# A change to a kernel

A Trainium2 kernel in raw Bass for eight cores. Each change is traced through the code before it is run; then its result is given, and at the end why.

## The inputs

From the reference program:

~~~python
D_MODEL = 1024
BATCH = 8
SEQ = 2048
DEPTH = 1
DEC_BATCH = 128
DEC_SEQ = 8
PAST_LEN = 16384
CONV_W = 4
LRU_WIDTH = D_MODEL
LRU_BLOCKS = 8
LRU_BLOCK = LRU_WIDTH // LRU_BLOCKS
LRU_C = 8.0
GDN_HEADS = 8
GDN_DK = 128
GDN_DV = 128
GDN_KEY_W = GDN_HEADS * GDN_DK
GDN_VAL_W = GDN_HEADS * GDN_DV
GDN_QKV_W = 2 * GDN_KEY_W + GDN_VAL_W
GDN_CHUNK = 64
NORM_EPS = 1e-6
IN_SPLITS = (LRU_WIDTH, LRU_WIDTH, GDN_QKV_W, GDN_VAL_W, GDN_HEADS, GDN_HEADS, D_MODEL, D_MODEL)
IN_WIDTH = sum(IN_SPLITS)
def setup_inputs(seed: int = 0) -> dict:
    key = jax.random.key(seed)
    ks = jax.random.split(key, 24)
    f32 = jnp.float32
    nrm = lambda k, shape, s: jax.random.normal(k, shape, f32) * s
    a_u = jax.random.uniform(ks[14], (DEPTH, LRU_WIDTH), f32, 0.9, 0.999)
    dt = jnp.exp(jax.random.uniform(ks[17], (DEPTH, GDN_HEADS), f32, np.log(0.001), np.log(0.1)))
    return {
        "x_prompt": nrm(ks[0], (BATCH, SEQ, D_MODEL), 1.0),
        "x_sample": nrm(ks[1], (DEC_BATCH, DEC_SEQ, D_MODEL), 1.0),
        "state_lru_conv": nrm(ks[2], (DEPTH, DEC_BATCH, CONV_W - 1, LRU_WIDTH), 1.0),
        "state_lru_h": nrm(ks[3], (DEPTH, DEC_BATCH, LRU_WIDTH), 0.5),
        "state_gdn_conv": nrm(ks[4], (DEPTH, DEC_BATCH, CONV_W - 1, GDN_QKV_W), 1.0),
        "state_gdn_S": nrm(ks[5], (DEPTH, DEC_BATCH, GDN_HEADS, GDN_DK, GDN_DV), 0.1),
        "norm_pre": 1.0 + nrm(ks[6], (DEPTH, D_MODEL), 0.05),
        "norm_post": 1.0 + nrm(ks[7], (DEPTH, D_MODEL), 0.05),
        "w_in": nrm(ks[8], (DEPTH, D_MODEL, IN_WIDTH), D_MODEL ** -0.5),
        "lru_conv_w": nrm(ks[9], (DEPTH, CONV_W, LRU_WIDTH), CONV_W ** -0.5),
        "lru_conv_b": nrm(ks[10], (DEPTH, LRU_WIDTH), 0.02),
        "lru_wa": nrm(ks[11], (DEPTH, LRU_BLOCKS, LRU_BLOCK, LRU_BLOCK), LRU_BLOCK ** -0.5),
        "lru_ba": nrm(ks[12], (DEPTH, LRU_WIDTH), 0.02),
        "lru_wx": nrm(ks[13], (DEPTH, LRU_BLOCKS, LRU_BLOCK, LRU_BLOCK), LRU_BLOCK ** -0.5),
        "lru_bx": nrm(ks[15], (DEPTH, LRU_WIDTH), 0.02),
        "lru_a_logit": jnp.log(a_u) - jnp.log1p(-a_u),
        "gdn_conv_w": nrm(ks[16], (DEPTH, CONV_W, GDN_QKV_W), CONV_W ** -0.5),
        "gdn_A_log": jnp.log(jax.random.uniform(ks[18], (DEPTH, GDN_HEADS), f32, 1.0, 16.0)),
        "gdn_dt_bias": dt + jnp.log(-jnp.expm1(-dt)),
        "gdn_norm_w": 1.0 + nrm(ks[19], (DEPTH, GDN_DV), 0.05),
        "w_br_lru": nrm(ks[20], (DEPTH, LRU_WIDTH, D_MODEL), LRU_WIDTH ** -0.5),
        "w_br_gdn": nrm(ks[21], (DEPTH, GDN_VAL_W, D_MODEL), GDN_VAL_W ** -0.5),
        "w_out": nrm(ks[22], (DEPTH, D_MODEL, D_MODEL), D_MODEL ** -0.5),
    }
~~~

## The kernel

This version passes the check below. Parts that the changes do not touch are left out, as marked.

~~~python
import numpy as np
import concourse.bass as bass
import concourse.mybir as mybir
from concourse.bass_utils import run_bass_kernel_spmd
from contextlib import ExitStack
F32 = mybir.dt.float32
BF16 = mybir.dt.bfloat16
F32R = mybir.dt.float32r
AF = mybir.ActivationFunctionType
ALU = mybir.AluOpType
NCORES = 8
D = 1024
KC = 8
NT = 17
TT = NT * 128
EPS = 1e-6
NV = 169
V_NPRE, V_LCW, V_LCB, V_LBA, V_LBX, V_LAL, V_GCW, V_GNW = 0, 8, 40, 48, 56, 64, 72, 168
SEGS = [(0, 512), (512, 1024), (1024, 1536), (1536, 2048), (2048, 2176)]
# ... lines 20 to 25 left out
    def up(self, ins, by=1):
        ins.then_inc(self.sem, by)
        self.n += by
        return self.n
class Eng:
    def __init__(self, e, seen):
        self.e = e
        self.seen = seen
    def wait_ge(self, sig, value):
        if value > self.seen.get(sig, 0):
            self.e.wait_ge(sig.sem, sig.base + value)
            self.seen[sig] = value
def levels(k):
    return 7 if k % 5 < 4 else 3
def gdn_order():
    when = []
    def put(t, *task):
        when.append((t, len(when), task))
    starts, burst = [], []
    tp = tc = th = 0.0
    ends = [(0.0, 0.0)] * 3
    for k in range(20):
        full = k % 5 < 4
# ... lines 49 to 55 stand in the diff
        tp += 36.0 * f
        tc = starts[-1][1] + 1.2 * (len(half) - 1) + 2.4 * (2 * levels(k) + 1 if full else 7)
# ... lines 58 to 69 left out
    for k in range(20):
        s = k % 5
        full = s < 4
# ... lines 73 to 108 stand in the diff
            put(t, "tr", k, x)
# ... lines 110 to 169 left out
def lru_order():
    when = []
    def put(t, *task):
        when.append((t, len(when), task))
    at = [23.0 * (i // 5) + 5.2 * (i % 5) for i in range(42)]
    for i in range(40):
        g, s = i // 5, i % 5
        t, t1 = at[i], at[i + 1]
# ... lines 178 to 180 left out
        put(t1 + 1.8, "cv", g, s)
# ... lines 182 to 189 stand in the diff
    for g in range(8):
# ... lines 191 to 195 left out
        for h in range(2):
            put(t + 11.6 + 0.2 * h, "sq", g, h)
            put(t + 12.8 + 2.4 * h, "bm", g, h)
            put(t + 15.0 + 2.8 * h, "sc", g, h)
# ... lines 200 to 207 stand in the diff
        self.nc = bass.Bass("TRN2", target_bir_lowering=False)
        self.st = ExitStack()
        self.nsb = 0
        self.live, self.idle = [], []
        self.seen = {e: {} for e in ("pe", "act", "dve", "pool", "sp")}
    def sig(self, name):
        if self.idle:
            s = Sig(name, *self.idle.pop())
        else:
            s = Sig(name, self.st.enter_context(self.nc.semaphore(name)), 0)
        self.live.append(s)
        return s
    def dsig(self, name):
        return Sig(name, self.st.enter_context(self.nc.semaphore(name)), 0)
    def end_phase(self):
        self.idle += [(s.sem, s.base + s.n) for s in self.live]
        self.live = []
    def sb(self, ph, name, shape, dt=F32):
        self.nsb += 1
        return ph.enter_context(self.nc.sbuf_tensor("s%d_%s" % (self.nsb, name), shape, dt))
    def bank(self, i, a=0, b=512):
        return self.pst[i // 2][:, (i % 2) * 512 + a:(i % 2) * 512 + b]
    def bank16(self, i):
        return self.pst[i // 2][:, (i % 2) * 512:(i % 2) * 512 + 512].bitcast(BF16)
    def xsrc(self, i):
        return self.xp[i * 128:(i + 1) * 128, :] if i < 16 else self.xs
    def ydst(self, i):
        return self.yp[i * 128:(i + 1) * 128, :] if i < 16 else self.ys
    def build(self):
        nc, st = self.nc, self.st
        with st:
            self.io()
            self.pst = [st.enter_context(nc.psum_tensor("ps%d" % i, [128, 1024], F32)) for i in range(4)]
# ... lines 241 to 249 left out
            with ExitStack() as ph:
                self.phase_gdn(ph)
                self.end_phase()
# ... lines 253 to 262 stand in the diff
                self.end_phase()
# ... lines 264 to 273 left out
        self.vecs_d, self.npost_d = i("vecs", [128, NV]), i("npost", [1, D])
        self.alog_d, self.dtb_d = i("alog", [1, 8]), i("dtb", [1, 8])
        self.winr, self.wba_d = i("winr", [64, 128, KC, 128]), i("wba", [128, KC, 16])
        self.wa_d, self.wx_d = i("wa", [128, 8, 128]), i("wx", [128, 8, 128])
        self.wbl_d, self.wbg_d = i("wbl", [8, 128, KC, 128]), i("wbg", [8, 128, KC, 128])
        self.wout_d = i("wout", [128, KC, D])
        self.grow_d = [nc.dram_tensor("grow%d" % a, [48, TT], BF16, kind="Internal").ap() for a in range(2)]
        self.yp, self.ys = o("yp", [2048, D]), o("ys", [128, D])
        self.o_plc, self.o_plh = o("o_plc", [3, D]), o("o_plh", [1, D])
        self.o_pgc, self.o_pgs = o("o_pgc", [3, 3072]), o("o_pgs", [8, 128, 128])
        self.o_slc, self.o_slh = o("o_slc", [48, D]), o("o_slh", [16, D])
        self.o_sgc, self.o_sgs = o("o_sgc", [48, 3072]), o("o_sgs", [16, 8, 128, 128])
    def persistent(self):
        st, sb = self.st, self.sb
        self.vecs = sb(st, "vecs", [128, NV])
        self.idf, self.idb = sb(st, "idf", [128, 128]), sb(st, "idb", [128, 128], BF16)
        self.onesb = sb(st, "onesb", [128, 2], BF16)
        self.ustr, self.ustr_b = sb(st, "ustr", [128, 128]), sb(st, "ustrb", [128, 128])
        self.W = [[sb(st, "w%d_%d" % (j, hh), [128, KC, 128], BF16) for j in range(4)] for hh in range(2)]
        self.w_in = [[self.dsig("w_in%d_%d" % (hh, j)) for j in range(4)] for hh in range(2)]
# ... lines 294 to 296 left out
        self.lcT, self.h0T, self.gcT = sb(st, "lcT", [128, 8, 48]), sb(st, "h0T", [128, 8, 16]), sb(st, "gcT", [128, 24, 51])
        self.xn, self.gdn_out = sb(st, "xn", [128, KC, TT], BF16), sb(st, "gdn_out", [128, KC, TT], BF16)
# ... lines 299 to 301 left out
        self.stg_lc, self.stg_lh = sb(st, "stg_lc", [128, 8, 51]), sb(st, "stg_lh", [128, 8, 17])
    def load_w(self, e, hh, j, src):
        self.w_in[hh][j].up(e.dma_start(out=self.W[hh][j][:], in_=src), 16)
    def early(self, ph):
        sb = self.sb
# ... lines 307 to 311 left out
        nc, sb = self.nc, self.sb
# ... lines 313 to 319 left out
        stp, stc, dv, av = self.sig("state_psum"), self.sig("state_copied"), self.sig("const_dve"), self.sig("const_act")
        with nc.Block() as block:
            @block.sync
            def _(e):
                q = Eng(e, self.seen["sp"])
                loaded.up(e.dma_start(out=self.vecs[:], in_=self.vecs_d), 16)
                loaded.up(e.dma_start(out=alog[:], in_=self.alog_d.broadcast_to([128, 8])), 16)
                loaded.up(e.dma_start(out=self.dtb[:], in_=self.dtb_d.broadcast_to([128, 8])), 16)
                st_in.up(e.dma_start(out=tmp[:, 0:D], in_=self.slc), 16)
                st_in.up(e.dma_start(out=tmp[:, D:D + 3072], in_=self.sgc), 16)
                st_in.up(e.dma_start(out=tmp2[:], in_=self.slh), 16)
                q.wait_ge(loaded, 48)
# ... lines 332 to 361 left out
            def _(e):
                q = Eng(e, self.seen["pe"])
                q.wait_ge(masks, 1)
                blkp.up(e.matmul(self.bank(0, 0, 128), lhsT=selT[:], rhs=selT[:], start=True, stop=True))
                q.wait_ge(st_in, 48)
                for b in range(4):
                    for g in range(8):
                        c = (b * 8 + g) * 128
                        i = e.transpose(out=self.bank(1 + b, g * 48, g * 48 + 48), in_=tmp[:, c:c + 128], identity=self.idf[0:48, 0:48])
                    stp.up(i)
                for g in range(8):
                    i = e.transpose(out=self.bank(5, g * 16, g * 16 + 16), in_=tmp2[:, g * 128:(g + 1) * 128], identity=self.idf[0:16, 0:16])
                stp.up(i)
            @block.vector
            def _(e):
                q = Eng(e, self.seen["dve"])
                q.wait_ge(blkp, 1)
                blks.up(e.tensor_copy(out=blk[:], in_=self.bank(0, 0, 128)))
                q.wait_ge(loaded, 48)
                dv.up(e.tensor_scalar(out=self.hb[:], in0=self.vecs[:, V_LBA:V_LBA + 16], scalar1=0.5, scalar2=None, op0=ALU.mult))
                q.wait_ge(av, 3)
                dv.up(e.tensor_scalar(out=self.hc[:], in0=clru[:], scalar1=-4.0, scalar2=None, op0=ALU.mult))
                dv.up(e.tensor_scalar(out=self.negA[:], in0=alog[:], scalar1=-1.0, scalar2=None, op0=ALU.mult))
                for b in range(4):
                    q.wait_ge(stp, b + 1)
                    dst = self.lcT[:] if b == 0 else self.gcT[:, (b - 1) * 8:b * 8, 3:51]
                    stc.up(e.tensor_copy(out=dst, in_=self.bank(1 + b, 0, 384).rearrange("p (g s) -> p g s", s=48)))
                q.wait_ge(stp, 5)
                stc.up(e.tensor_scalar(out=self.h0T[:], in0=self.bank(5, 0, 128).rearrange("p (g s) -> p g s", s=16), scalar1=2.0, scalar2=None,
                                       op0=ALU.mult))
            @block.scalar
            def _(e):
                q = Eng(e, self.seen["act"])
                q.wait_ge(loaded, 48)
                av.up(e.activation(out=clru[:], in_=self.vecs[:, V_LAL:V_LAL + 8], func=AF.Exp, scale=-1.0))
                q.wait_ge(av, 1)
                av.up(e.activation(out=clru[:], in_=clru[:], func=AF.Ln, bias=1.0))
                q.wait_ge(av, 2)
                av.up(e.activation(out=alog[:], in_=alog[:], func=AF.Exp))
    def phase_a(self, ph):
        nc, sb = self.nc, self.sb
        NB = 4
        xt = [sb(ph, "xt%d" % i, [128, D]) for i in range(NB)]
        x16 = [sb(ph, "x16_%d" % i, [128, D], BF16) for i in range(NB)]
        junk, ss = sb(ph, "junk", [128, D], BF16), sb(ph, "ssA", [128, NT])
# ... lines 407 to 414 left out
        rs, av = self.sig("x_rstd"), self.sig("a_act")
# ... lines 416 to 420 left out
            def _(e):
                q = Eng(e, self.seen["sp"])
                for i in range(NT):
                    q.wait_ge(x16s, i - NB + 1)
                    xin[i % NB].up(e.dma_start(out=xt[i % NB][:], in_=self.xsrc(i)), 16)
                for a in range(2):
                    q.wait_ge(rcp, 3 * a + 3)
                    row_out.up(e.dma_start(out=self.grow_d[a], in_=gst[a][:]), 16)
                q.wait_ge(row_out, 32)
            @block.gpsimd
            def _(e):
                wba_in.up(e.dma_start(out=wba[:], in_=self.wba_d), 16)
                ones6.up(e.memset(g6[0][:, :, :, 0:3], 1.0))
                ones6.up(e.memset(g6[1][:, :, :, 3:6], 1.0))
# ... lines 435 to 534 left out
    def phase_gdn(self, ph):
        nc, sb, sig = self.nc, self.sb, self.sig
        order = gdn_order()
        V = self.vecs
        num, S, units, wides = {}, {}, [], []
        for task in order:
# ... lines 541 to 548 left out
            if nm in ("proj", "conv", "ssum", "dec", "ont"):
                wides.append(task)
        uidx = {u: i for i, u in enumerate(units)}
        wide = {task: i for i, task in enumerate(wides)}
# ... lines 553 to 559 stand in the diff
        zbuf = [sb(ph, "gzb%d" % i, [128, 516], F32R) for i in range(3)]
# ... lines 561 to 567 stand in the diff
        nlam = [sb(ph, "gnl%d" % i, [128, 4, 2]) for i in range(3)]
        kt, vr = ([sb(ph, "g%s%d" % (n, i), [128, 4, 128], BF16) for i in range(2)] for n in ("kt", "vr"))
        gD, gS = ([sb(ph, "g%s%d" % (n, i), [128, 4, 128]) for i in range(2)] for n in ("D", "S"))
        kg = [sb(ph, "gkg%d" % i, [128, 4, 128], BF16) for i in range(2)]
        py = [[sb(ph, "gpy%d_%d" % (j, i), [128, 4, 2, 128], BF16) for j in range(2)] for i in range(2)]
# ... lines 573 to 579 left out
        on, junk = sb(ph, "gon", [128, 4, 128], BF16), sb(ph, "gjk", [128, 2, 128], BF16)
# ... lines 581 to 588 left out
        v_q, v_s32, dv, av, lv_ = sig("gram_q"), sig("s32"), sig("gdn_dve"), sig("gdn_act"), sig("gdn_pool")
        def done(*task):
            return S[task[0]], num[task]
# ... lines 592 to 599 left out
        def ntok(k):
            return SEGS[seg(k)][1] - SEGS[seg(k)][0]
# ... lines 602 to 637 left out
        def wide_read(o):
            if o[0] == "proj":
                return zdone(*o[1:]) if o[3] < 3 else done("silu", *o[1:])
# ... lines 641 to 647 stand in the diff
        def wbank(task):
            return wide[task] % 2
# ... lines 650 to 658 left out
        def zcopy(q, task, copy, count):
# ... lines 660 to 662 left out
            q.wait_ge(*done("proj", k, hh, j))
            q.wait_ge(S["conv"], ci - 2)
# ... lines 665 to 675 left out
        with nc.Block() as block:
# ... lines 677 to 702 left out
            def _(e):
# ... lines 704 to 710 left out
                for task in order:
# ... lines 712 to 726 left out
                    elif nm == "hs":
# ... lines 728 to 730 left out
                        q.wait_ge(*done("zin", k, hh, j))
                        S[nm].up(e.tensor_copy(out=halo[:, hh * 3 + j, 0:3], in_=z[:, 512:515]))
                    elif nm == "sqr":
                        hh, j = task[2:]
                        c = kq[k % 3][:, 0:nb(k) if seg(k) < 4 else 1, hh, 1 - j, :]
                        q.wait_ge(*done("silu", k, hh, j))
                        if k >= 1:
                            q.wait_ge(*done("ssum", k - 1))
                        S[nm].up(e.tensor_tensor(out=v3(sqb[hh][j][:, 0:ntok(k)]), in0=c, in1=c, op=ALU.mult))
# ... lines 740 to 746 stand in the diff
                        S[nm].up(diag(k, hh, j))
                    elif nm == "lam":
                        c, h = ntok(k) // 128, heads(k)
                        q.wait_ge(*done("rs", k))
# ... lines 751 to 756 left out
                    elif nm == "lms":
# ... lines 758 to 760 left out
                        q.wait_ge(*done("lam", k))
                        d = lv_.up(e.tensor_tensor(out=b4(gS[x][:, 0:n, :]), in0=m4(usm, k), in1=bs(lam[k % 3], k, x), op=ALU.mult))
                        q.wait_ge(lv_, d)
                        q.wait_ge(*done("dexp", k, x))
# ... lines 765 to 988 left out
            @block.vector
            def _(e):
# ... lines 991 to 997 stand in the diff
                        q.wait_ge(*done("tr", k, x))
                        q.wait_ge(*done("rs", k))
                        S[nm].up(e.tensor_tensor(out=b4(vr[x][:, 0:n, :]), in0=b4(v3(self.bank16(half(x, 1))[:, 0:n * 128])), in1=bs(ir[k % 2], k, x), op=ALU.mult))
                    elif nm == "qa":
# ... lines 1002 to 1005 left out
                        q.wait_ge(*done("lms", k, x))
# ... lines 1007 to 1107 left out
            def _(e):
                q = Eng(e, self.seen["act"])
                for task in order:
# ... lines 1111 to 1113 left out
                    elif nm == "silu":
# ... lines 1115 to 1117 left out
                        if j == 3:
                            q.wait_ge(*done("proj", k, hh, j))
                            src, dst = self.bank(wbank(("proj", k, hh, j)), 0, n), self.gdn_out[:, heads(k) + hh, c0:c1]
                        else:
                            q.wait_ge(*done("conv", k, hh, j))
                            src = v3(self.bank(wbank(("conv", k, hh, j)), 0, n))
                            if j == 2:
                                if k >= 2:
                                    q.wait_ge(*done("tr", k - 2, 1 if seg(k - 2) < 4 else 0))
                                dst = vf[k % 2][:, 0:c, hh, :]
                            else:
                                if k >= 3:
                                    q.wait_ge(*chain_done(k - 3))
                                dst = kq[k % 3][:, 0:c, hh, 1 - j, :]
                        S[nm].up(e.activation(out=dst, in_=src, func=AF.Silu))
                    elif nm == "dexp":
                        x, n = task[2], nb(k)
                        q.wait_ge(*done("dec", k, x))
# ... lines 1136 to 1151 stand in the diff
                    elif nm == "ktc":
# ... lines 1153 to 1214 left out
    def phase_lru(self, ph):
        nc, sb, sig = self.nc, self.sb, self.sig
        order = lru_order()
        V, W, w_in = self.vecs, self.W, self.w_in
        num, S = {}, {}
# ... lines 1220 to 1227 left out
        xh = [sb(ph, "lxh%d" % i, [128, 512], BF16) for i in range(2)]
        xf = [sb(ph, "lxf%d" % i, [128, 512]) for i in range(2)]
# ... lines 1230 to 1234 left out
        dv, av, lv_, l_dg = sig("lru_dve"), sig("lru_act"), sig("lru_pool"), sig("lru_diag")
        def done(*task):
            return S[task[0]], num[task]
# ... lines 1238 to 1244 left out
        def ntok(s):
            return SEGS[s][1] - SEGS[s][0]
# ... lines 1247 to 1253 left out
        def slot(g, s):
            return num[("x", g, s)] - 1
# ... lines 1256 to 1275 left out
        with nc.Block() as block:
            @block.gpsimd
            def _(e):
# ... lines 1279 to 1283 left out
                for task in order:
                    nm, g, s = task
                    i2 = g % 2
                    if nm == "zi":
# ... lines 1288 to 1292 left out
                        elif s < 4:
                            q.wait_ge(*zc_done(i - 1))
# ... lines 1295 to 1313 stand in the diff
                        if g > 0:
# ... lines 1315 to 1317 left out
                    elif nm == "bm":
# ... lines 1319 to 1321 left out
                        q.wait_ge(*done("b1", g, 1 if h == 0 else 4))
# ... lines 1323 to 1335 left out
            def _(e):
                q = Eng(e, self.seen["pe"])
                for task in order:
# ... lines 1339 to 1350 left out
                    elif nm == "cv":
# ... lines 1352 to 1357 left out
                        for t in range(4):
                            src = z[:, t:t + n] if s < 4 else z3(z)[:, :, t:t + 8]
                            dst = self.bank(4 + i % 2, 0, n) if s < 4 else s8(self.bank(4 + i % 2, 0, n))
                            ins = e.matmul(dst, lhsT=dg[g % 2][:, t, :], rhs=src, start=(t == 0), stop=(t == 3))
                        S[nm].up(ins)
                    elif nm == "ri":
                        i, n = slot(g, s), ntok(s)
                        q.wait_ge(w_in[1][0], 80)
                        q.wait_ge(w_in[1][1], 80)
                        q.wait_ge(*done("xh", g, s))
# ... lines 1368 to 1371 left out
            def _(e):
                q = Eng(e, self.seen["act"])
                for task in order:
                    nm, g, s = task
# ... lines 1376 to 1387 stand in the diff
                        ab_free(q, g, h)
                        av.up(e.activation(out=ab(g, h)[0][:, cols(s)], in_=self.bank(6, 0, n), func=AF.Tanh, scale=0.5, bias=self.hb[:, g:g + 1]))
                        q.wait_ge(S["b1"], i - 1)
# ... lines 1391 to 1407 left out
            def _(e):
                q = Eng(e, self.seen["dve"])
                for task in order:
                    nm, g, s = task
# ... lines 1412 to 1417 stand in the diff
                        q.wait_ge(*done("sl", g, s))
                        S[nm].up(e.scalar_tensor_tensor(out=t, in0=t, scalar=1.0, in1=self.bank(2 + i % 2, 0, n), op0=ALU.add, op1=ALU.mult))
                    elif nm == "b1":
                        i, n, h = slot(g, s), ntok(s), half(s)
                        q.wait_ge(*done("th", g, s))
                        q.wait_ge(*done("xf", g, s))
# ... lines 1424 to 1444 left out
                    elif nm == "ou":
                        h = s
                        w = 1024 + 128 * h
                        q.wait_ge(*done("sc", g, h))
# ... lines 1449 to 1491 stand in the diff
                for u, (c, s) in enumerate(units):
                    w = SEGS[s][1] - SEGS[s][0]
                    q.wait_ge(v_t, 2 * (u - 1))
# ... lines 1495 to 1500 stand in the diff
                for u, (c, s) in enumerate(units):
                    w = SEGS[s][1] - SEGS[s][0]
                    q.wait_ge(l_m, u - 1)
                    for j, (t, o) in enumerate(((s3, t1), (s4, t2))):
                        q.wait_ge(a_t, 2 * u + j + 1)
# ... lines 1506 to 1599 stand in the diff
        _NC_CACHE["nc"] = K().build()
# ... lines 1601 to 1603 left out
def kernel(x_prompt, x_sample, state_lru_conv, state_lru_h, state_gdn_conv, state_gdn_S,
# ... lines 1605 to 1608 left out
    winr = _f(wcat.reshape(KC, 128, 64, 128).transpose(2, 1, 0, 3))
# ... lines 1610 to 1614 left out
    wout = _f(np.asarray(w_out)[0].reshape(KC, 128, D).transpose(1, 0, 2))
# ... lines 1616 to 1648 left out
~~~

## The check

Each version is built for the chip and then run in the instruction-level simulator with its race detector on. The run must end, and the outputs must be finite and agree with the reference within bounds. A version can fail by a data race, a semaphore race, a deadlock, NaN or inf, wrong values, a read of memory that it has not written, or a refusal by the build. The simulator fills memory that was never written with NaN and refuses most reads of bytes that still belong to an earlier tile. The race detector takes semaphore waits and drains, with what follows from them, as order. Queue order serves between TensorE's matmuls and transposes, except in the row-tile case below; on another engine it does not order a compute instruction's write after an earlier compute instruction's read, whatever the distance. It also counts as data races, when nothing orders them, two engines on one PSUM bank and 32-partition quadrant, reads included; two matmuls from different row tiles of one tiling mode into one bank and quadrant; and two Pool instructions in which different Q7 cores both read or both write the same 16 partitions, the cores being counted from each operand's start partition. A wait on an engine's compute instruction covers its earlier compute instructions. Most reads of SBUF or PSUM bytes last written under another tensor's name are refused, padding included.

## Change 1, to the kernel above

~~~diff
--- before.py
+++ after.py
@@ -49,7 +49,7 @@
         half = (0, 1) if full else (0,)
         tp = max(tp, ends[-3][1] - 4.0)
         f = 1.0 if full else 0.55
-        burst.append(tp + 25.3 * f)
+        burst.append(tp + (28.2 if full else 16.2))
         tc = max(tc, tp + 36.0 * f, ends[-2][1] - (8.0 if k % 5 != 1 else 1.0))
         th = max(th, tc + 1.2 * (len(half) - 1) + 2.4 * (2 * levels(k) + 1 if full else 7))
         starts.append((tp, tc, th))
@@ -73,36 +73,40 @@
         f = 1.0 if full else 0.55
         tp, tc, th = starts[k]
         half = (0, 1) if full else (0,)
+        gap, late = (4.3, 2.1) if full else (2.4, 1.2)
         for n, (hh, j) in enumerate(((0, 1), (1, 1), (0, 0), (1, 0), (0, 2), (1, 2))):
-            t = 4.3 * n
-            put(tp + f * t, "proj", k, hh, j)
-            put(tp + f * (t - 1.0), "zin", k, hh, j)
-            put(tp + f * (t + 1.9), "zcd" if j == 0 else "zca", k, hh, j)
+            t = tp + gap * n
+            put(t, "proj", k, hh, j)
+            put(t - 0.6, "zin", k, hh, j)
+            put(t + 1.9 * f, "zcd" if j == 0 else "zca", k, hh, j)
             if s < 3:
-                put(tp + f * (t + 2.6), "hs", k, hh, j)
-            t += 6.4 if n < 5 else 5.4
-            put(tp + f * t, "conv", k, hh, j)
-            put(tp + f * (t + 1.1), "silu", k, hh, j)
+                put(t + 2.6, "hs", k, hh, j)
+            t += gap + (late if n < 5 else 0.0)
+            put(t, "conv", k, hh, j)
+            t += 1.2 if full else 0.6
+            put(t, "silu", k, hh, j)
             if j < 2:
-                put(tp + f * (t + 1.9), "sqr", k, hh, j)
+                put(t + 0.7, "sqr", k, hh, j)
         for hh in range(2):
-            t = 29.0 + 3.5 * hh
-            put(tp + f * t, "proj", k, hh, 3)
-            put(tp + f * (t + 2.0), "silu", k, hh, 3)
+            t = tp + (30.0 + 3.4 * hh if full else 17.4 + 1.2 * hh)
+            put(t, "proj", k, hh, 3)
+            put(t + (2.0 if full else 1.2), "silu", k, hh, 3)
         if s == 4:
             for n, (hh, j) in enumerate(((0, 1), (1, 1), (0, 0), (1, 0), (0, 2), (1, 2), (0, 3), (1, 3))):
-                if k < 19 or (hh, j) not in ((1, 2), (1, 3)):
-                    put(tp + f * (4.3 * n + 3.0 if j < 3 else 34.6 + hh), "wld", k // 5 + 1, hh, j)
+                put(tp + (2.4 * n + 2.0 if j < 3 else 19.5 + hh), "wld", k // 5 + 1, hh, j)
                 if j < 3 and k < 19:
-                    put(tp + f * (4.3 * n + 8.0), "dcv", k // 5 + 1, hh, j)
+                    put(tp + 2.4 * n + 4.6, "dcv", k // 5 + 1, hh, j)
+        t = tp + (24.9 if full else 13.7)
         put(tp, "rows", k)
-        put(tp + f * 24.6, "ssum", k)
-        put(tp + f * 25.5, "rs", k)
-        put(tp + f * 28.0, "lam", k)
+        put(t, "ssum", k)
+        put(t + 0.8, "ssc", k)
+        t = tp + (26.8 if full else 15.4)
         for x in half:
-            put(tp + f * (24.8 + 2.3 * x), "dec", k, x)
-            put(tp + f * (25.3 + 2.6 * x), "dexp", k, x)
-            put(tp + f * (29.0 + 2.6 * x), "lms", k, x)
+            put(t + 0.8 * x, "dec", k, x)
+            put(t + 1.4 + 1.4 * x, "dexp", k, x)
+            put(t + 4.0 + 2.6 * x, "lms", k, x)
+        put(t + 2.1, "rs", k)
+        put(t + 3.2, "lam", k)
         e = 2.4
         for x in half:
             t = tc + 1.2 * x
@@ -182,8 +186,8 @@
         put(t + 2.8 if s < 4 else t + 1.0, "gt", g, s)
         put(t + 4.7 if s < 4 else t + 1.9, "sl", g, s)
         put(t + 5.4 if s < 4 else t + 2.5, "gm", g, s)
-        put(t1 + 3.0, "xf", g, s)
-        put(t1 + 3.7, "xh", g, s)
+        put(t1 + 3.0, "xh", g, s)
+        put(t1 + 3.7, "xf", g, s)
         put(t1 + 4.9, "ri", g, s)
         put(t1 + 5.5, "th", g, s)
         put(t1 + 6.9, "b1", g, s)
@@ -200,8 +204,7 @@
             put(t + 17.5 + 4.1 * h, "ou", g, h)
         if g < 7:
             put(t - 13.0, "dl", g + 1, 0)
-        if g < 6:
-            put(t + 1.2, "wl", g + 2, 0)
+        put(t + 1.2, "wl", g + 2, 0)
     return [task for t, i, task in sorted(when)]
 class K:
     def __init__(self):
@@ -253,10 +256,6 @@
             self.lru_out = self.sb(st, "lru_out", [128, KC, TT], BF16)
             with ExitStack() as ph:
                 self.phase_lru(ph)
-                self.end_phase()
-            self.merged = self.sb(st, "merged", [128, KC, TT], BF16)
-            with ExitStack() as ph:
-                self.phase_merge(ph)
                 self.end_phase()
             with ExitStack() as ph:
                 self.phase_out(ph)
@@ -553,7 +552,8 @@
         reads = [task for task in order if task[0] in ("qc", "sc")]
         convs = [task[1:] for task in wides if task[0] == "conv"]
         W, w_in = self.W, self.w_in
-        lru_w = {(0, 0): self.winr[0], (0, 1): self.winr[1], (0, 2): self.winr[8], (0, 3): self.winr[9], (1, 0): self.wa_d, (1, 1): self.wx_d}
+        later = {(0, 0): self.winr[0], (0, 1): self.winr[1], (0, 2): self.winr[8], (0, 3): self.winr[9], (1, 0): self.wa_d, (1, 1): self.wx_d,
+                 (1, 2): self.winr[48], (1, 3): self.winr[56]}
         dg = [[sb(ph, "gdg%d_%d" % (j, hh), [128, 4, 128], F32R) for j in range(3)] for hh in range(2)]
         kq = [sb(ph, "gkq%d" % i, [128, 4, 2, 2, 128], BF16) for i in range(3)]
         vf = [sb(ph, "gvf%d" % i, [128, 4, 2, 128], BF16) for i in range(2)]
@@ -561,7 +561,8 @@
         halo = sb(ph, "ghalo", [128, 6, 4], F32R)
         sqb = [[sb(ph, "gsq%d_%d" % (hh, j), [128, 512], BF16) for j in range(2)] for hh in range(2)]
         row = [sb(ph, "grow%d" % i, [6, 2, 512], BF16) for i in range(2)]
-        lsum, rr = sb(ph, "glsum", [128, 4, 2]), sb(ph, "grr", [128, 4, 2])
+        sums = sb(ph, "gsum", [128, 16])
+        lsum, rr = (sums[:, 8 * a:8 * a + 8].rearrange("p (c h) -> p c h", h=2) for a in range(2))
         ir = [sb(ph, "gir%d" % i, [128, 4, 2]) for i in range(2)]
         qe = [sb(ph, "gqe%d" % i, [128, 4, 2]) for i in range(4)]
         lam = [sb(ph, "glam%d" % i, [128, 4, 2]) for i in range(3)]
@@ -641,7 +642,7 @@
             if o[0] == "conv":
                 return done("silu", *o[1:])
             if o[0] == "ssum":
-                return done("rs", *o[1:])
+                return done("ssc", *o[1:])
             if o[0] == "dec":
                 return done("dexp", *o[1:])
             return done("go", *o[1:])
@@ -740,7 +741,7 @@
                     elif nm == "wld":
                         hh, j = task[2:]
                         q.wait_ge(*done("proj", 5 * k - 1, hh, j))
-                        self.load_w(e, hh, j, lru_w[(hh, j)] if k == 4 else self.winr[16 + 8 * j + 2 * k + hh])
+                        self.load_w(e, hh, j, later[(hh, j)] if k == 4 else self.winr[16 + 8 * j + 2 * k + hh])
                     elif nm == "dcv":
                         hh, j = task[2:]
                         q.wait_ge(*done("conv", 5 * k - 1, hh, j))
@@ -991,7 +992,13 @@
                 q = Eng(e, self.seen["dve"])
                 for task in order:
                     nm, k = task[0], task[1]
-                    if nm == "zcd":
+                    if nm == "ssc":
+                        n = ntok(k) // 64
+                        q.wait_ge(*done("ssum", k))
+                        q.wait_ge(S["lam"], k)
+                        S[nm].up(e.tensor_copy(out=sums[:].rearrange("p (a n) -> p a n", a=2)[:, :, 0:n],
+                                               in_=self.bank(wbank(("ssum", k)), 0, 16).rearrange("p (a n) -> p a n", a=2)[:, :, 0:n]))
+                    elif nm == "zcd":
                         zcopy(q, task, lambda o, i: e.tensor_copy(out=o, in_=i), dv)
                     elif nm == "vrc":
                         x, n = task[2], nb(k)
@@ -1136,16 +1143,14 @@
                         q.wait_ge(*prior("qa", k, x))
                         S[nm].up(e.activation(out=gD[x][:, 0:n, :], in_=v3(self.bank(wbank(("dec", k, x)), 0, n * 128)), func=AF.Exp))
                     elif nm == "rs":
-                        c, b = ntok(k) // 128, wbank(("ssum", k))
-                        sv = self.bank(b, 0, 16).rearrange("p (a c h) -> p a c h", a=2, h=2)
-                        q.wait_ge(*done("ssum", k))
-                        q.wait_ge(S["lam"], k)
+                        c = ntok(k) // 128
+                        q.wait_ge(*done("ssc", k))
                         if k >= 2:
                             q.wait_ge(*done("vrc", k - 2, 1 if seg(k - 2) < 4 else 0))
                         if k >= 4:
                             q.wait_ge(*done("orr", k - 4, 1 if seg(k - 4) < 4 else 0))
-                        t = av.up(e.activation(out=lsum[:, 0:c, :], in_=sv[:, 0, 0:c, :], func=AF.Ln, bias=EPS))
-                        av.up(e.activation(out=qe[k % 4][:, 0:c, :], in_=sv[:, 1, 0:c, :], func=AF.Identity, scale=128.0 * EPS, bias=128.0 * EPS * EPS))
+                        av.up(e.activation(out=qe[k % 4][:, 0:c, :], in_=rr[:, 0:c, :], func=AF.Identity, scale=128.0 * EPS, bias=128.0 * EPS * EPS))
+                        t = av.up(e.activation(out=lsum[:, 0:c, :], in_=lsum[:, 0:c, :], func=AF.Ln, bias=EPS))
                         q.wait_ge(av, t)
                         av.up(e.activation(out=rr[:, 0:c, :], in_=lsum[:, 0:c, :], func=AF.Exp, scale=-1.0))
                         S[nm].up(e.activation(out=ir[k % 2][:, 0:c, :], in_=lsum[:, 0:c, :], func=AF.Exp, scale=0.5))
@@ -1295,19 +1300,14 @@
                             S[nm].up(e.tensor_copy(out=z[:, 0:3], in_=zb[(i - 1) % 3][:, 512:515]))
                         else:
                             S[nm].up(e.tensor_copy(out=z3(z)[:, :, 0:3], in_=self.lcT[:, g, :].rearrange("p (s i) -> p s i", i=3)))
-                    elif nm == "xh":
-                        i, n = slot(g, s), ntok(s)
-                        q.wait_ge(*done("xf", g, s))
-                        q.wait_ge(S["ri"], i - 1)
-                        S[nm].up(e.tensor_copy(out=xh[i % 2][:, 0:n], in_=xf[i % 2][:, 0:n]))
                     elif nm == "dl":
                         q.wait_ge(S["cv"], num[("cv", g - 2, 4)] if g >= 2 else 0)
                         diag(g)
                     elif nm == "wl":
                         q.wait_ge(*done("x", g - 2, 4))
-                        self.load_w(e, 0, i2, self.winr[g])
+                        self.load_w(e, 0, i2, self.winr[g] if g < 8 else (self.wbl_d[0], self.winr[49])[g - 8])
                         q.wait_ge(*done("gt", g - 2, 4))
-                        self.load_w(e, 0, 2 + i2, self.winr[8 + g])
+                        self.load_w(e, 0, 2 + i2, self.winr[8 + g] if g < 8 else (self.wbg_d[0], self.winr[57])[g - 8])
                     elif nm == "a2":
                         h = s
                         q.wait_ge(*done("ea", g, h))
@@ -1376,12 +1376,11 @@
                     i2 = g % 2
                     if nm == "za":
                         S[nm].up(zcopy(q, g, s, lambda o, i: e.copy(out=o, in_=i), av))
-                    elif nm == "xf":
+                    elif nm == "xh":
                         i, n = slot(g, s), ntok(s)
                         q.wait_ge(*done("cv", g, s))
-                        q.wait_ge(S["xh"], i - 1)
-                        q.wait_ge(S["b1"], i - 1)
-                        S[nm].up(e.activation(out=xf[i % 2][:, 0:n], in_=self.bank(4 + i % 2, 0, n), func=AF.Identity, bias=V[:, V_LCB + g:V_LCB + g + 1]))
+                        q.wait_ge(S["ri"], i - 1)
+                        S[nm].up(e.activation(out=xh[i % 2][:, 0:n], in_=self.bank(4 + i % 2, 0, n), func=AF.Identity, bias=V[:, V_LCB + g:V_LCB + g + 1]))
                     elif nm == "th":
                         i, n, h = slot(g, s), ntok(s), half(s)
                         q.wait_ge(*done("ri", g, s))
@@ -1412,6 +1411,12 @@
                     i2 = g % 2
                     if nm == "zd":
                         S[nm].up(zcopy(q, g, s, lambda o, i: e.tensor_copy(out=o, in_=i), dv))
+                    elif nm == "xf":
+                        i, n = slot(g, s), ntok(s)
+                        q.wait_ge(*done("xh", g, s))
+                        q.wait_ge(S["b1"], i - 1)
+                        S[nm].up(e.tensor_scalar(out=xf[i % 2][:, 0:n], in0=self.bank(4 + i % 2, 0, n), scalar1=V[:, V_LCB + g:V_LCB + g + 1], scalar2=None,
+                                                 op0=ALU.add))
                     elif nm == "gm":
                         i, n, h = num[task] - 1, ntok(s), half(s)
                         t = sg[i2][h][:, cols(s)]
@@ -1449,43 +1454,108 @@
                         q.wait_ge(*done("gm", g, 1 if h == 0 else 4))
                         S[nm].up(e.scalar_tensor_tensor(out=self.lru_out[:, g, 1024 * h:1024 * h + w], in0=mm[h][:], scalar=0.25, in1=sg[i2][h][:],
                                                         op0=ALU.mult, op1=ALU.mult))
-    def phase_merge(self, ph):
+    def phase_out(self, ph):
         nc, sb, sig = self.nc, self.sb, self.sig
-        wm = [[sb(ph, "mw%d_%d" % (i, j), [128, KC, 128], BF16) for j in range(4)] for i in range(2)]
+        NB = 4
+        merged = sb(ph, "merged", [128, KC, TT], BF16)
         s3, s4, t1, t2 = ([sb(ph, "m%s%d" % (n, i), [128, 512]) for i in range(2)] for n in ("s3", "s4", "t1", "t2"))
-        w_in = [[self.dsig("mw_in%d_%d" % (i, j)) for j in range(4)] for i in range(2)]
+        wout, npb = sb(ph, "wout16", [128, KC, D], BF16), sb(ph, "npb", [128, D])
+        ss, junk = sb(ph, "ssD", [128, NT]), t2[1]
+        W, w_in = self.W, self.w_in
+        place = [((1, 2, 4), (1, 3, 4), (0, 0, 8), (0, 2, 8)), ((0, 1, 8), (0, 3, 8), (1, 0, 5), (1, 1, 5))]
+        scr = self.xn[:].rearrange("p k t -> p (k t)").bitcast(F32)
+        yt = [scr[:, i * D:(i + 1) * D] for i in range(NB)]
+        xr = [scr[:, (NB + i) * D:(NB + i + 1) * D] for i in range(NB)]
+        scr2 = self.gdn_out[:].rearrange("p k t -> p (k t)").bitcast(F32)
+        olc, ogc, olh = scr2[0:102, 0:512], scr2[0:102, 512:2048], scr2[0:68, 2048:2304]
         p_m, a_t, v_t, l_m = sig("m_psum"), sig("m_tanh"), sig("m_prod"), sig("merged")
+        wo_in, np_in, xr_in = self.dsig("wout_in"), self.dsig("npost_in"), [self.dsig("xr_in%d" % i) for i in range(NB)]
+        p_st, a_st, st_out = sig("st_psum"), sig("st_rows"), self.dsig("st_out")
+        p_y, a_y, a_ss, v_y, l_y, y_out = sig("y_psum"), sig("y_copied"), sig("y_rstd"), sig("y_scaled"), sig("y_added"), [self.dsig("y_out%d" % i) for i in range(NB)]
+        av = sig("out_act")
         units = [(c, s) for c in range(8) for s in range(5)]
+        NU = len(units)
         src = [self.xn, self.xn, self.lru_out, self.gdn_out]
+        def weights(c, j):
+            hh, i, n = place[c % 2][j]
+            return W[hh][i], w_in[hh][i], 16 * (n + c // 2 + 1)
         with nc.Block() as block:
             @block.gpsimd
             def _(e):
                 q = Eng(e, self.seen["pool"])
-                def load(c):
-                    for j, d in enumerate((self.winr[48 + c], self.winr[56 + c], self.wbl_d[c], self.wbg_d[c])):
-                        w_in[c % 2][j].up(e.dma_start(out=wm[c % 2][j][:], in_=d), 16)
-                load(0)
-                load(1)
+                def load(c, which):
+                    for j in which:
+                        t, s, n = weights(c, j)
+                        s.up(e.dma_start(out=t[:], in_=(self.winr[48 + c], self.winr[56 + c], self.wbl_d[c], self.wbg_d[c])[j]), 16)
+                load(1, (2, 3))
                 for u, (c, s) in enumerate(units):
                     c0, c1 = SEGS[s]
                     if s == 0 and 1 <= c < 7:
                         q.wait_ge(p_m, 4 * u)
-                        load(c + 1)
+                        load(c + 1, range(4))
+                    if (c, s) == (2, 2):
+                        wo_in.up(e.dma_start(out=wout[:], in_=self.wout_d), 16)
                     q.wait_ge(v_t, 2 * u + 2)
-                    l_m.up(e.tensor_tensor(out=self.merged[:, c, c0:c1], in0=t1[u % 2][:, 0:c1 - c0], in1=t2[u % 2][:, 0:c1 - c0], op=ALU.add))
+                    l_m.up(e.tensor_tensor(out=merged[:, c, c0:c1], in0=t1[u % 2][:, 0:c1 - c0], in1=t2[u % 2][:, 0:c1 - c0], op=ALU.add))
+                for i in range(NT - 1):
+                    q.wait_ge(xr_in[i % NB], 16 * (i // NB + 1))
+                    q.wait_ge(v_y, i + 1)
+                    l_y.up(e.tensor_tensor(out=yt[i % NB], in0=yt[i % NB], in1=xr[i % NB], op=ALU.add))
+            @block.sync
+            def _(e):
+                q = Eng(e, self.seen["sp"])
+                def load(i):
+                    xr_in[i % NB].up(e.dma_start(out=xr[i % NB], in_=self.xsrc(i)), 16)
+                np_in.up(e.dma_start(out=npb[:], in_=self.npost_d.broadcast_to([128, D])), 16)
+                q.wait_ge(p_m, 4 * NU - 2)
+                for i in range(NB):
+                    load(i)
+                for i in range(NT):
+                    q.wait_ge(l_y, i + 1)
+                    y_out[i % NB].up(e.dma_start(out=self.ydst(i), in_=yt[i % NB]), 16)
+                    if i + NB < NT:
+                        load(i + NB)
+                for s in y_out:
+                    q.wait_ge(s, s.n)
             @block.tensor
             def _(e):
                 q = Eng(e, self.seen["pe"])
                 for u, (c, s) in enumerate(units):
                     c0, c1 = SEGS[s]
                     for j in range(4):
-                        q.wait_ge(w_in[c % 2][j], 16 * (c // 2 + 1))
+                        t, ws, n = weights(c, j)
+                        q.wait_ge(ws, n)
                         if u >= 2:
                             q.wait_ge(*((a_t, 2 * (u - 2) + j + 1) if j < 2 else (v_t, 2 * (u - 2) + j - 1)))
                         for k in range(KC):
-                            i = e.matmul(self.bank(2 * j + u % 2, 0, c1 - c0), lhsT=wm[c % 2][j][:, k, :], rhs=src[j][:, k, c0:c1],
+                            i = e.matmul(self.bank(2 * j + u % 2, 0, c1 - c0), lhsT=t[:, k, :], rhs=src[j][:, k, c0:c1],
                                          start=(k == 0), stop=(k == KC - 1))
                         p_m.up(i)
+                q.wait_ge(wo_in, 16)
+                q.wait_ge(a_t, 2 * NU)
+                for i in range(NT):
+                    q.wait_ge(l_m, NU - 4 + min(i // 4, 4))
+                    for hf in range(2):
+                        q.wait_ge(a_y, 2 * (i - 2) + hf + 1)
+                        for k in range(KC):
+                            ins = e.matmul(self.bank(2 * (i % 2) + hf), lhsT=merged[:, k, i * 128:(i + 1) * 128], rhs=wout[:, k, hf * 512:(hf + 1) * 512],
+                                           start=(k == 0), stop=(k == KC - 1))
+                        p_y.up(ins)
+                q.wait_ge(v_t, 2 * NU)
+                for b in range(3):
+                    for g in range(4):
+                        t = self.gcT[:, 8 * b + 2 * g:8 * b + 2 * g + 2, :].rearrange("p g s -> p (g s)")
+                        ins = e.transpose(out=self.bank(4 + b)[0:102, g * 128:(g + 1) * 128], in_=t, identity=self.idf[:])
+                    p_st.up(ins)
+                for g in range(4):
+                    t = self.stg_lc[:, 2 * g:2 * g + 2, :].rearrange("p g s -> p (g s)")
+                    ins = e.transpose(out=self.bank(7)[0:102, g * 128:(g + 1) * 128], in_=t, identity=self.idf[:])
+                p_st.up(ins)
+                q.wait_ge(a_st, 1)
+                for g in range(2):
+                    t = self.stg_lh[:, 4 * g:4 * g + 4, :].rearrange("p g s -> p (g s)")
+                    ins = e.transpose(out=self.bank(4)[0:68, g * 128:(g + 1) * 128], in_=t, identity=self.idf[:])
+                p_st.up(ins)
             @block.scalar
             def _(e):
                 q = Eng(e, self.seen["act"])
@@ -1495,6 +1565,44 @@
                     for j, t in enumerate((s3, s4)):
                         q.wait_ge(p_m, 4 * u + j + 1)
                         a_t.up(e.activation(out=t[u % 2][:, 0:w], in_=self.bank(2 * j + u % 2, 0, w), func=AF.Tanh, scale=0.5))
+                q.wait_ge(l_m, NU)
+                for i in range(NT):
+                    t, c = yt[i % NB], ss[:, i:i + 1]
+                    if i >= NB:
+                        q.wait_ge(y_out[i % NB], 16 * (i // NB))
+                    for hf in range(2):
+                        q.wait_ge(p_y, 2 * i + hf + 1)
+                        a_y.up(e.copy(out=t[:, hf * 512:(hf + 1) * 512], in_=self.bank(2 * (i % 2) + hf)))
+                    q.wait_ge(a_y, 2 * i + 2)
+                    q.wait_ge(av, av.n)
+                    av.up(e.activation(out=junk[:].bitcast(BF16), in_=t, func=AF.Square, accum_out=c))
+                    q.wait_ge(av, av.n)
+                    av.up(e.activation(out=c, in_=c, func=AF.Ln, scale=1.0 / D, bias=4.0 * EPS))
+                    q.wait_ge(av, av.n)
+                    a_ss.up(e.activation(out=c, in_=c, func=AF.Exp, scale=-0.5))
+                for b in range(3):
+                    q.wait_ge(p_st, b + 1)
+                    a_st.up(e.copy(out=ogc[:, b * 512:(b + 1) * 512], in_=self.bank(4 + b)[0:102, :]))
+                q.wait_ge(p_st, 4)
+                a_st.up(e.copy(out=olc, in_=self.bank(7)[0:102, :]))
+                q.wait_ge(p_st, 5)
+                a_st.up(e.copy(out=olh, in_=self.bank(4)[0:68, 0:256]))
+                q.wait_ge(a_st, 5)
+                for p in range(2):
+                    for out, n in ((self.o_pgc, 0), (self.o_sgc, 3)):
+                        m = 3 if n == 0 else 48
+                        st_out.up(e.dma_start(out=out.rearrange("i (g p c) -> p i g c", p=2, c=128)[p],
+                                              in_=ogc[51 * p + n:51 * p + n + m, :].rearrange("i (g c) -> i g c", c=128)), 16)
+                    for out, n in ((self.o_plc, 0), (self.o_slc, 3)):
+                        m = 3 if n == 0 else 48
+                        st_out.up(e.dma_start(out=out.rearrange("i (g p c) -> p i g c", p=2, c=128)[p],
+                                              in_=olc[51 * p + n:51 * p + n + m, :].rearrange("i (g c) -> i g c", c=128)), 16)
+                for p in range(4):
+                    for out, n in ((self.o_plh, 0), (self.o_slh, 1)):
+                        m = 1 if n == 0 else 16
+                        st_out.up(e.dma_start(out=out.rearrange("i (g p c) -> p i g c", p=4, c=128)[p],
+                                              in_=olh[17 * p + n:17 * p + n + m, :].rearrange("i (g c) -> i g c", c=128)), 16)
+                q.wait_ge(st_out, st_out.n)
             @block.vector
             def _(e):
                 q = Eng(e, self.seen["dve"])
@@ -1506,94 +1614,14 @@
                         q.wait_ge(p_m, 4 * u + j + 3)
                         v_t.up(e.scalar_tensor_tensor(out=o[u % 2][:, 0:w], in0=t[u % 2][:, 0:w], scalar=1.0, in1=self.bank(4 + 2 * j + u % 2, 0, w),
                                                       op0=ALU.add, op1=ALU.mult))
-    def phase_out(self, ph):
-        nc, sb, sig = self.nc, self.sb, self.sig
-        NB = 4
-        wout, npb = sb(ph, "wout16", [128, KC, D], BF16), sb(ph, "npb", [128, D])
-        ss, junk = sb(ph, "ssD", [128, NT]), sb(ph, "junkd", [128, D], BF16)
-        scr = self.xn[:].rearrange("p k t -> p (k t)").bitcast(F32)
-        yt = [scr[:, i * D:(i + 1) * D] for i in range(NB)]
-        xr = [scr[:, (NB + i) * D:(NB + i + 1) * D] for i in range(NB)]
-        scr2 = self.gdn_out[:].rearrange("p k t -> p (k t)").bitcast(F32)
-        olc, olh, ogc = scr2[0:51, 0:D], scr2[0:17, D:2 * D], scr2[0:51, 2 * D:2 * D + 3072]
-        w_in, np_in, xr_in = self.dsig("wout_in"), self.dsig("npost_in"), [self.dsig("xr_in%d" % i) for i in range(NB)]
-        p_st, v_st, st_out = sig("st_psum"), sig("st_rows"), self.dsig("st_out")
-        p_y, a_y, a_ss, v_y, l_y, y_out = sig("y_psum"), sig("y_copied"), sig("y_rstd"), sig("y_scaled"), sig("y_added"), [self.dsig("y_out%d" % i) for i in range(NB)]
-        av = sig("out_act")
-        stage = [(self.stg_lc[:, g, :], olc, g, 51) for g in range(8)] + [(self.stg_lh[:, g, :], olh, g, 17) for g in range(8)]
-        stage += [(self.gcT[:, g, :], ogc, g, 51) for g in range(24)]
-        with nc.Block() as block:
-            @block.gpsimd
-            def _(e):
-                q = Eng(e, self.seen["pool"])
-                w_in.up(e.dma_start(out=wout[:], in_=self.wout_d), 16)
-                for i in range(NT):
-                    q.wait_ge(xr_in[i % NB], 16 * (i // NB + 1))
-                    q.wait_ge(v_y, i + 1)
-                    l_y.up(e.tensor_tensor(out=yt[i % NB], in0=yt[i % NB], in1=xr[i % NB], op=ALU.add))
-            @block.sync
-            def _(e):
-                q = Eng(e, self.seen["sp"])
-                def load(i):
-                    xr_in[i % NB].up(e.dma_start(out=xr[i % NB], in_=self.xsrc(i)), 16)
-                np_in.up(e.dma_start(out=npb[:], in_=self.npost_d.broadcast_to([128, D])), 16)
-                for i in range(NB):
-                    load(i)
-                q.wait_ge(v_st, 16)
-                for d, t in ((self.o_plc, olc[0:3, :]), (self.o_slc, olc[3:51, :]), (self.o_plh, olh[0:1, :]), (self.o_slh, olh[1:17, :])):
-                    st_out.up(e.dma_start(out=d, in_=t), 16)
-                q.wait_ge(v_st, 40)
-                st_out.up(e.dma_start(out=self.o_pgc, in_=ogc[0:3, :]), 16)
-                st_out.up(e.dma_start(out=self.o_sgc, in_=ogc[3:51, :]), 16)
-                for i in range(NT):
-                    q.wait_ge(l_y, i + 1)
-                    y_out[i % NB].up(e.dma_start(out=self.ydst(i), in_=yt[i % NB]), 16)
-                    if i + NB < NT:
-                        load(i + NB)
-                q.wait_ge(st_out, 96)
-                for s in y_out:
-                    q.wait_ge(s, s.n)
-            @block.tensor
-            def _(e):
-                q = Eng(e, self.seen["pe"])
-                for j, (src, dst, g, n) in enumerate(stage):
-                    q.wait_ge(v_st, j - 3)
-                    p_st.up(e.transpose(out=self.pst[2 + j % 4 // 2][0:n, (j % 2) * 512:(j % 2) * 512 + 128], in_=src, identity=self.idf[:]))
-                q.wait_ge(w_in, 16)
-                for i in range(NT):
-                    for hf in range(2):
-                        q.wait_ge(a_y, 2 * (i - 2) + hf + 1)
-                        for k in range(KC):
-                            ins = e.matmul(self.bank(2 * (i % 2) + hf), lhsT=self.merged[:, k, i * 128:(i + 1) * 128], rhs=wout[:, k, hf * 512:(hf + 1) * 512],
-                                           start=(k == 0), stop=(k == KC - 1))
-                        p_y.up(ins)
-            @block.scalar
-            def _(e):
-                q = Eng(e, self.seen["act"])
-                for i in range(NT):
-                    t, c = yt[i % NB], ss[:, i:i + 1]
-                    if i >= NB:
-                        q.wait_ge(y_out[i % NB], 16 * (i // NB))
-                    for hf in range(2):
-                        q.wait_ge(p_y, 2 * i + hf + 1)
-                        a_y.up(e.copy(out=t[:, hf * 512:(hf + 1) * 512], in_=self.bank(2 * (i % 2) + hf)))
-                    q.wait_ge(a_y, 2 * i + 2)
-                    q.wait_ge(av, av.n)
-                    av.up(e.activation(out=junk[:], in_=t, func=AF.Square, accum_out=c))
-                    q.wait_ge(av, av.n)
-                    av.up(e.activation(out=c, in_=c, func=AF.Ln, scale=1.0 / D, bias=4.0 * EPS))
-                    q.wait_ge(av, av.n)
-                    a_ss.up(e.activation(out=c, in_=c, func=AF.Exp, scale=-0.5))
-            @block.vector
-            def _(e):
-                q = Eng(e, self.seen["dve"])
-                for j, (src, dst, g, n) in enumerate(stage):
-                    q.wait_ge(p_st, j + 1)
-                    v_st.up(e.tensor_copy(out=dst[:, g * 128:(g + 1) * 128], in_=self.pst[2 + j % 4 // 2][0:n, (j % 2) * 512:(j % 2) * 512 + 128]))
                 q.wait_ge(np_in, 16)
                 for i in range(NT):
                     q.wait_ge(a_ss, i + 1)
                     v_y.up(e.scalar_tensor_tensor(out=yt[i % NB], in0=yt[i % NB], scalar=ss[:, i:i + 1], in1=npb[:], op0=ALU.mult, op1=ALU.mult))
+                i = NT - 1
+                q.wait_ge(xr_in[i % NB], 16 * (i // NB + 1))
+                q.wait_ge(v_y, NT)
+                l_y.up(e.tensor_tensor(out=yt[i % NB], in0=yt[i % NB], in1=xr[i % NB], op=ALU.add))
 _NC_CACHE = {}
 def _program():
     if "nc" not in _NC_CACHE:
~~~

### Trace

1. The hunks in order.
   - `gdn_order`: `burst` and the put times move; a task `ssc` appears; "wld" loses its k<19 filter.
   - `lru_order`: "xh" and "xf" swap times; "wl" now runs to g+2 = 9.
   - `build`: `phase_merge` and its `end_phase` go.
   - `phase_gdn`: `later` adds (1,2) and (1,3); `lsum`/`rr` become views of `sums`; `wide_read` of ssum is "ssc"; ssc on DVE; "rs" reads SBUF.
   - `phase_lru`: xh moves Pool to ACT, xf moves ACT to DVE; wl loads merge weights for g = 8, 9.
   - `phase_out`: merge and output share one Block; weights in `W`, junk in `t2[1]`, paired transposes, state DMAs on ACT, the last `l_y` on DVE.

2. GDN wide order, full segment. proj at 0, 4.3, ..., 21.5; conv at 6.4, 10.7, 15.0, 19.3, 23.6, 25.8; ssum 24.9; dec 26.8 and 27.6; proj j=3 at 30.0 and 33.4. Each reuses the bank of the task two earlier. ssum needs the zca of the proj at 21.5 (23.4). The conv at 25.8 needs the silu of the conv at 23.6 (24.8). dec0 needs ssc (25.7), and dec1 needs the silu at 27.0. proj (0,3) needs dexp0 (28.2), and proj (1,3) needs dexp1 (29.6). Short segment: ssum 13.7, c5 14.4, ssc 14.5, dec 15.4, proj 17.4 needs silu 15.0, proj 18.6 needs dexp 16.8. Setting aside "ont" tasks in lines left out, every dependency sits earlier, so these queues form no cycle.

3. ssc. Does the copy match the old layout? The bank was `(a c h)` with a=2, h=2, so a steps by 8; `sums` splits its 16 columns the same way, with n = 8 (512/64) or 2 (128/64) = c·h. DVE may read PSUM and writes SBUF in fp32. Overwriting is held by `q.wait_ge(S["lam"], k)`: lam(k-1) waits rs(k-1), which ends the ACT reads. In "rs", qe reads `rr`, Ln runs in place on `lsum`, then `q.wait_ge(av, t)` precedes the write of `rr`; a wait on Ln covers the earlier qe read. Closed.

4. Weight counts. (1,2) and (1,3) get a first load plus four "wld" loads: 80. `weights(0, 0)` asks 16·(4+0+1) = 80. (0,0) gets five, then LRU g = 2, 4, 6, 8: nine, 144; the request is 16·(8+1) = 144, with `wbl_d[0]` for j=2. (0,1) after g=9 holds `winr[49]`, also 144, for c=1 j=0. (1,0) is at 80, `load(1, (2, 3))` brings 96, and the request is 16·(5+0+1) = 96. c=2 asks 96 on (1,2) and 160 on (0,0), met by `load(2)` after `p_m` 20, when all of c=0 has been read. c=7 is loaded at c=6. Closed.

5. LRU xh/xf. Two engines read bank 4+i%2: does anything order them? xf waits `done("xh", g, s)`. xh waits cv and `S["ri"]` at i-1; xf waits `S["b1"]` at i-1. The bank release in "cv" is in lines left out; if it names xf, xf now follows both reads. At i=2, xf needs one b1, which is earlier on DVE. Operands are legal: ACT and DVE read PSUM, and the bias is a [128,1] AP of `vecs`.

6. Space in `phase_out`. Printed persistent tensors: 676 + 512 + 256 + 4 + 1024 + 16384 + 1536 + 512 + 4896 + 34816 + 34816 + 1632 + 544 = 97608. `lru_out` 34816 and `merged` 34816 give 167240. s/t 16384, wout 16384, npb 4096, ss 68 give 204172. The limit is about 212992, leaving 8820 for unseen lines. The passing merge phase reached 200008 plus the same unseen part. Growth is about 4 KiB; no overflow is shown.

7. Scratch reuse. `xr` overwrites `xn`: SP waits `p_m` 4·40-2 = 158, the last j=0,1 matmuls, and j=2,3 do not read xn. `yt` and junk are written by ACT after `l_m` 40, which implies all products and all matmuls; the Pool reads of `t2[1]` are then over. The bitcast gives 1024 bf16. Square over Square is held by `av.n`. `ogc` lies in `gdn_out` and is also behind `l_m` 40.

8. PSUM. y uses banks 0-3 after `a_t` 80; transposes use 4-7 after `v_t` 80; the second use of bank 4 follows `a_st` 1. y tile i waits l_m 36 + min(i//4, 4): tile 0 needs units through u=35 (36), tile 16 all 40. Transposes: two groups of 51 give 102 rows; row 51p+s of column block G is group 2G+p, matching `(g p c)` with p=2. `stg_lh` gives 68 rows with p=4. Values agree.

9. `l_y` now has two incrementers. Pool does i = 0..15, each after `v_y` i+1. DVE does i = 16: `q.wait_ge(xr_in[0], 80)`, `q.wait_ge(v_y, NT)`, then `l_y.up(...)`. SP waits `l_y` 1, 2, ..., 17. Can DVE's increment arrive before Pool's 14th, 15th or 16th?

10. What orders DVE behind Pool? xr_in[0] at 80 means load(16), issued in SP's iteration 12 after `l_y` 13. v_y 17 needs a_ss 17, and ACT's i=16 needs `y_out[0]` 64, the store of i=12, again `l_y` 13. v_y itself is DVE's own counter and says nothing of Pool. So Pool adds 13, 14 and 15 are unordered against DVE's increment; the Trainium skill's architecture page says engines run in parallel and synchronize only through semaphores.

11. Consequence. With Pool at 15, DVE's increment makes 16 and SP's wait for 16 passes although `yt[3]` (i=15) has not had its residual added. The waits for 14, 15 and 16 can each be met by different increments. Likely timing would favour Pool, but no wait enforces it. Store 15 against Pool's add is the same hole as a data race, behind the semaphore.

12. Weighing. GDN, LRU, weight counts, layouts and scratch close on printed waits; space is plausible. The shared `l_y` is the fault that stands, and it lies in the order itself rather than in timing. The forecast is a semaphore race on `l_y`, with correct values likely in the run itself.

Verdict before the run: it fails with a semaphore race (chance of passing: 17 in 100).

### Result

The version failed with a semaphore race.

~~~text
SemaphoreRace: DVE (I-20576) increments semaphore 170:km from 64 to 65 and is not ordered after SP (I-18040)'s wait for it >= 62, which can be met by Pool (I-17986) (incremented it to 62) and also by this update: on hardware the wait may pass after either.
~~~

## Trying a fix

Steps 9 to 11 found it: 170:km is `l_y`, starting at 48. DVE's 64 to 65 is tile 16's add; SP's wait for 62 is tile 13's. Counting that add on DVE-only `v_y` separates it, without holding DVE behind Pool.

~~~diff
--- before.py
+++ after.py
@@ -1512,5 +1512,8 @@
                     load(i)
                 for i in range(NT):
-                    q.wait_ge(l_y, i + 1)
+                    if i < NT - 1:
+                        q.wait_ge(l_y, i + 1)
+                    else:
+                        q.wait_ge(v_y, NT + 1)
                     y_out[i % NB].up(e.dma_start(out=self.ydst(i), in_=yt[i % NB]), 16)
                     if i + NB < NT:
@@ -1622,5 +1625,5 @@
                 q.wait_ge(xr_in[i % NB], 16 * (i // NB + 1))
                 q.wait_ge(v_y, NT)
-                l_y.up(e.tensor_tensor(out=yt[i % NB], in0=yt[i % NB], in1=xr[i % NB], op=ALU.add))
+                v_y.up(e.tensor_tensor(out=yt[i % NB], in0=yt[i % NB], in1=xr[i % NB], op=ALU.add))
 _NC_CACHE = {}
 def _program():
~~~

`l_y` now has Pool alone and ends at 16; `v_y` has DVE alone and ends at 18, after DVE's wait for 17. SP stores tile 16 at 18, and Pool's waits stop at 16. No semaphore or buffer is added. The remaining risk is a second fault in the last store or in the paired state transposes and their DMAs, which may not have been reached. Their printed counts and layouts agree, so a pass is likely. Chance of passing: 85 in 100.

The patched version passed the check.

The run confirms that the pair on `l_y` is gone and that no second fault hid behind it in the simulator; the patched version was not run on a chip. The patch cures the fault: each of `l_y` and `v_y` has one engine counting on it, and the wait for `NT + 1` can be met by the last add alone. It gives up nothing: the add stays on DVE and does not wait for Pool. The printed lines show no other place to mend.

## Why change 1 failed

A count that a wait did not include is safe when its increment is ordered after the wait, or after the increments that the wait counted; here it was ordered after neither, which is what the message reports. Before the change Pool made all 17 increments, in sequence on one queue, so each value had one meaning. A chip could be harmed, though not run: SP could store a `yt` tile before its residual is added, since per the Trainium skill's architecture page engines synchronize only through semaphores.

The trace in hindsight. Steps 9 and 10 decided it, and they hold: they found the second incrementer and how far back DVE's waits reach. Step 2 sets aside "ont" tasks and step 5 the "cv" release, both in left-out lines; step 4's first loads and step 6's remaining space are not printed either. The patched version keeps those lines and passes, which settles these doubts for the simulator. Step 11's "Likely timing would favour Pool" is a guess that no run on a chip tested. The companion race it names, store 15 against Pool's add, is gone in the patched version, where only Pool's own adds can meet that wait.

To carry over. When one iteration of a counted loop moves to another engine, check, for every wait that its increment of the shared semaphore could help to meet without being counted, that the increment is ordered after that wait or after the increments that the wait counts; a wait on data counters such as `v_y` and `xr_in` may reach back only part of the way.
